# Attention stage reworked: heads in pairs, softmax normalised before the value product, output accumulated transposed in PSUM; SBUF trimmed to pay for one more probability buffer

A Trainium2 kernel in Tile, reviewed for correctness before it was run.

## The reference

~~~python
import jax, jax.numpy as jnp
from jax import lax
import numpy as np
D_MODEL = 1024
BATCH = 1
SEQ = 256
DEPTH = 2
GRID_W = 64
NA_HEADS = 4
NA_HEAD_DIM = 64
NA_KH = 8
NA_KW = 16
NA_QB = 16
MLA_HEADS = 4
MLA_Q_LORA = 256
MLA_KV_LORA = 128
MLA_NOPE = 64
MLA_ROPE = 32
MLA_V = 64
GQA_HEADS = 8
GQA_KV_HEADS = 2
GQA_HEAD_DIM = 64
N_BRANCHES = 3
FFN_HIDDEN = -(-8 * D_MODEL // (3 * 256)) * 256
Q_BLOCK = 128
ROPE_THETA = 10000.0
AXIAL_THETA = 10000.0
NORM_EPS = 1e-6
N_MOD = 6
kernel_name = "hybrid_na_mla_gqa_encoder"
def _in_splits():
    return ([NA_HEADS * NA_HEAD_DIM] * 3
            + [MLA_Q_LORA, MLA_KV_LORA, MLA_ROPE]
            + [GQA_HEADS * GQA_HEAD_DIM, GQA_KV_HEADS * GQA_HEAD_DIM, GQA_KV_HEADS * GQA_HEAD_DIM]
            + [D_MODEL] * N_BRANCHES)
def _in_cols():
    return int(sum(_in_splits()))
def rms_norm(x, g):
    xf = x.astype(jnp.float32)
    y = xf * lax.rsqrt(jnp.mean(xf * xf, axis=-1, keepdims=True) + NORM_EPS)
    return (y * g.astype(jnp.float32)).astype(x.dtype)
def rope(x, pos, theta):
    d = x.shape[-1]
    half = d // 2
    inv_freq = 1.0 / (theta ** (jnp.arange(half, dtype=jnp.float32) / half))
    ang = pos[:, None] * inv_freq[None, :]
    ang = ang.reshape((ang.shape[0],) + (1,) * (x.ndim - 3) + (half,))
    cos, sin = jnp.cos(ang), jnp.sin(ang)
    xf = x.astype(jnp.float32)
    x1, x2 = xf[..., :half], xf[..., half:]
    return jnp.concatenate([x1 * cos - x2 * sin, x2 * cos + x1 * sin], axis=-1).astype(x.dtype)
def axial_rope(x, row, col):
    h = x.shape[-1] // 2
    return jnp.concatenate([rope(x[..., :h], row, AXIAL_THETA), rope(x[..., h:], col, AXIAL_THETA)], axis=-1)
def blocked_attention(q, k, v, scale):
    B, S, KVH, G, dk = q.shape
    dv = v.shape[-1]
    nb = S // Q_BLOCK
    qb = jnp.moveaxis(q.reshape(B, nb, Q_BLOCK, KVH, G, dk), 1, 0)
    def one_block(qi):
        s = jnp.einsum('bqkgd,bskd->bkgqs', qi, k, preferred_element_type=jnp.float32) * scale
        p = jax.nn.softmax(s, axis=-1)
        return jnp.einsum('bkgqs,bskd->bqkgd', p.astype(v.dtype), v)
    o = lax.map(one_block, qb)
    return jnp.moveaxis(o, 0, 1).reshape(B, S, KVH * G * dv)
def neighborhood_attention(q, k, v, rpb):
    B, S, H, d = q.shape
    rows = S // GRID_W
    kh = min(NA_KH, rows)
    kw = NA_KW
    n_cb = GRID_W // NA_QB
    band = NA_QB + kw
    scale = d ** -0.5
    qg = q.reshape(B, rows, GRID_W, H, d)
    kg = k.reshape(B, rows, GRID_W, H, d)
    vg = v.reshape(B, rows, GRID_W, H, d)
    cb_start = jnp.clip(jnp.arange(n_cb) * NA_QB - kw // 2, 0, GRID_W - band)
    band_cols = cb_start[:, None] + jnp.arange(band)[None, :]
    q_cols = (jnp.arange(n_cb) * NA_QB)[:, None] + jnp.arange(NA_QB)[None, :]
    win_start = jnp.clip(q_cols - kw // 2, 0, GRID_W - kw)
    bc = band_cols[:, None, :]
    col_valid = (bc >= win_start[..., None]) & (bc < win_start[..., None] + kw)
    col_off = jnp.clip(bc - q_cols[..., None], -(kw - 1), kw - 1) + (kw - 1)
    rpb_cols = rpb[:, :, col_off]
    def one_row(r):
        rs = jnp.clip(r - kh // 2, 0, rows - kh)
        k_rows = lax.dynamic_slice_in_dim(kg, rs, kh, axis=1)
        v_rows = lax.dynamic_slice_in_dim(vg, rs, kh, axis=1)
        k_band = k_rows[:, :, band_cols]
        v_band = v_rows[:, :, band_cols]
        q_row = lax.dynamic_index_in_dim(qg, r, axis=1, keepdims=False).reshape(B, n_cb, NA_QB, H, d)
        s = jnp.einsum('bnqhd,bknjhd->bhnqkj', q_row, k_band, preferred_element_type=jnp.float32) * scale
        row_off = rs + jnp.arange(kh) - r + (NA_KH - 1)
        bias = jnp.transpose(rpb_cols[:, row_off], (0, 2, 3, 1, 4))
        s = s + bias[None].astype(jnp.float32)
        s = jnp.where(col_valid[None, None, :, :, None, :], s, -jnp.inf)
        p = jax.nn.softmax(s.reshape(B, H, n_cb, NA_QB, kh * band), axis=-1)
        p = p.reshape(B, H, n_cb, NA_QB, kh, band)
        o = jnp.einsum('bhnqkj,bknjhd->bnqhd', p.astype(v.dtype), v_band)
        return o.reshape(B, GRID_W, H, d)
    out = lax.map(one_row, jnp.arange(rows))
    return jnp.moveaxis(out, 0, 1).reshape(B, S, H * d)
def hybrid_layer(x, c, ada_w, ada_b, norm_mix_g, norm_ffn_g, w_in, na_rpb,
                 mla_q_norm_g, mla_kv_norm_g, mla_w_uq, mla_w_ukv, gqa_q_norm_g, gqa_k_norm_g,
                 w_br_na, w_br_mla, w_br_gqa, w_out, ffn_w_gate_up, ffn_w_down, pos_t, pos_row, pos_col):
    B, S, D = x.shape
    mod = jax.nn.silu(c) @ ada_w + ada_b
    sh_m, sc_m, g_m, sh_f, sc_f, g_f = [m[:, None, :] for m in jnp.split(mod, N_MOD, axis=-1)]
    h = rms_norm(x, norm_mix_g) * (1 + sc_m) + sh_m
    proj = h @ w_in
    idx = [int(i) for i in np.cumsum(_in_splits())[:-1]]
    (qa, ka, va, cq, ckv, kr, qc, kc, vc, ga, gb, gc) = jnp.split(proj, idx, axis=-1)
    o_na = neighborhood_attention(qa.reshape(B, S, NA_HEADS, NA_HEAD_DIM),
                                  ka.reshape(B, S, NA_HEADS, NA_HEAD_DIM),
                                  va.reshape(B, S, NA_HEADS, NA_HEAD_DIM), na_rpb)
    q_b = (rms_norm(cq, mla_q_norm_g) @ mla_w_uq).reshape(B, S, MLA_HEADS, MLA_NOPE + MLA_ROPE)
    q_nope, q_pe = q_b[..., :MLA_NOPE], rope(q_b[..., MLA_NOPE:], pos_t, ROPE_THETA)
    kv_b = (rms_norm(ckv, mla_kv_norm_g) @ mla_w_ukv).reshape(B, S, MLA_HEADS, MLA_NOPE + MLA_V)
    k_nope, v_b = kv_b[..., :MLA_NOPE], kv_b[..., MLA_NOPE:]
    k_pe = jnp.broadcast_to(rope(kr, pos_t, ROPE_THETA)[:, :, None, :], (B, S, MLA_HEADS, MLA_ROPE))
    q_full = jnp.concatenate([q_nope, q_pe], axis=-1)[:, :, :, None, :]
    k_full = jnp.concatenate([k_nope, k_pe], axis=-1)
    o_mla = blocked_attention(q_full, k_full, v_b, (MLA_NOPE + MLA_ROPE) ** -0.5)
    q_c = axial_rope(rms_norm(qc.reshape(B, S, GQA_HEADS, GQA_HEAD_DIM), gqa_q_norm_g), pos_row, pos_col)
    k_c = axial_rope(rms_norm(kc.reshape(B, S, GQA_KV_HEADS, GQA_HEAD_DIM), gqa_k_norm_g), pos_row, pos_col)
    v_c = vc.reshape(B, S, GQA_KV_HEADS, GQA_HEAD_DIM)
    q_c = q_c.reshape(B, S, GQA_KV_HEADS, GQA_HEADS // GQA_KV_HEADS, GQA_HEAD_DIM)
    o_gqa = blocked_attention(q_c, k_c, v_c, GQA_HEAD_DIM ** -0.5)
    merged = (jax.nn.sigmoid(ga) * (o_na @ w_br_na)
              + jax.nn.sigmoid(gb) * (o_mla @ w_br_mla)
              + jax.nn.sigmoid(gc) * (o_gqa @ w_br_gqa))
    x = x + g_m * (merged @ w_out)
    h = rms_norm(x, norm_ffn_g) * (1 + sc_f) + sh_f
    gate, up = jnp.split(h @ ffn_w_gate_up, 2, axis=-1)
    x = x + g_f * ((jax.nn.silu(gate) * up) @ ffn_w_down)
    return x
def setup_inputs(seed: int = 0) -> dict:
    key = jax.random.key(seed)
    ks = jax.random.split(key, 24)
    f32 = jnp.float32
    def w(k, shape, fan_in):
        return jax.random.normal(k, shape, f32) * fan_in ** -0.5
    def gain(k, shape):
        return 1.0 + 0.02 * jax.random.normal(k, shape, f32)
    L, D = DEPTH, D_MODEL
    return {
        "x": jax.random.normal(ks[0], (BATCH, SEQ, D), f32),
        "c": jax.random.normal(ks[1], (BATCH, D), f32),
        "ada_w": w(ks[2], (L, D, N_MOD * D), D),
        "ada_b": 0.02 * jax.random.normal(ks[3], (L, N_MOD * D), f32),
        "norm_mix_g": gain(ks[4], (L, D)),
        "norm_ffn_g": gain(ks[5], (L, D)),
        "w_in": w(ks[6], (L, D, _in_cols()), D),
        "na_rpb": 0.1 * jax.random.normal(ks[7], (L, NA_HEADS, 2 * NA_KH - 1, 2 * NA_KW - 1), f32),
        "mla_q_norm_g": gain(ks[8], (L, MLA_Q_LORA)),
        "mla_kv_norm_g": gain(ks[9], (L, MLA_KV_LORA)),
        "mla_w_uq": w(ks[10], (L, MLA_Q_LORA, MLA_HEADS * (MLA_NOPE + MLA_ROPE)), MLA_Q_LORA),
        "mla_w_ukv": w(ks[11], (L, MLA_KV_LORA, MLA_HEADS * (MLA_NOPE + MLA_V)), MLA_KV_LORA),
        "gqa_q_norm_g": gain(ks[12], (L, GQA_HEAD_DIM)),
        "gqa_k_norm_g": gain(ks[13], (L, GQA_HEAD_DIM)),
        "w_br_na": w(ks[14], (L, NA_HEADS * NA_HEAD_DIM, D), NA_HEADS * NA_HEAD_DIM),
        "w_br_mla": w(ks[15], (L, MLA_HEADS * MLA_V, D), MLA_HEADS * MLA_V),
        "w_br_gqa": w(ks[16], (L, GQA_HEADS * GQA_HEAD_DIM, D), GQA_HEADS * GQA_HEAD_DIM),
        "w_out": w(ks[17], (L, D, D), D),
        "ffn_w_gate_up": w(ks[18], (L, D, 2 * FFN_HIDDEN), D),
        "ffn_w_down": w(ks[19], (L, FFN_HIDDEN, D), FFN_HIDDEN),
        "final_norm_g": gain(ks[20], (D,)),
    }
def reference(x, c, ada_w, ada_b, norm_mix_g, norm_ffn_g, w_in, na_rpb, mla_q_norm_g, mla_kv_norm_g,
              mla_w_uq, mla_w_ukv, gqa_q_norm_g, gqa_k_norm_g, w_br_na, w_br_mla, w_br_gqa, w_out,
              ffn_w_gate_up, ffn_w_down, final_norm_g):
    S = x.shape[1]
    t = jnp.arange(S, dtype=jnp.int32)
    pos_t = t.astype(jnp.float32)
    pos_row = (t // GRID_W).astype(jnp.float32)
    pos_col = (t % GRID_W).astype(jnp.float32)
    for l in range(DEPTH):
        x = hybrid_layer(x, c, ada_w[l], ada_b[l], norm_mix_g[l], norm_ffn_g[l], w_in[l], na_rpb[l],
                         mla_q_norm_g[l], mla_kv_norm_g[l], mla_w_uq[l], mla_w_ukv[l],
                         gqa_q_norm_g[l], gqa_k_norm_g[l], w_br_na[l], w_br_mla[l], w_br_gqa[l], w_out[l],
                         ffn_w_gate_up[l], ffn_w_down[l], pos_t, pos_row, pos_col)
    return rms_norm(x, final_norm_g)
_drawn_inputs = setup_inputs
def setup_inputs(seed=0):
    import zlib
    import numpy as np
    out = dict(_drawn_inputs(seed))
    spreads = {}
    factors = {'norm_mix_g': 6.47,
     'norm_ffn_g': 3.02,
     'na_rpb': 4.574,
     'mla_q_norm_g': 8.0,
     'mla_kv_norm_g': 8.0,
     'gqa_q_norm_g': 8.0,
     'gqa_k_norm_g': 8.0,
     'final_norm_g': 2.969}
    for name, (base, spread) in spreads.items():
        noise = np.random.default_rng([zlib.crc32(name.encode()), seed]).standard_normal(out[name].shape)
        drawn = base * np.exp(spread * noise) if base else spread * noise
        out[name] = __import__('jax').numpy.asarray(drawn.astype(out[name].dtype))
    for name, factor in factors.items():
        out[name] = (out[name] * factor).astype(out[name].dtype)
    return out
~~~

## The kernel before

This version passed the check below.

Parts that the change does not touch are left out, as marked.

~~~python
from contextlib import ExitStack
import numpy as np
import concourse.bass as bass
import concourse.tile as tile
from concourse import mybir
from concourse._compat import with_exitstack
F32 = mybir.dt.float32
F32R = mybir.dt.float32r
AF = mybir.ActivationFunctionType
ALU = mybir.AluOpType
AX = mybir.AxisListType
P = 128
L = 2
S = 256
D = 1024
NT = S // P
KC = D // P
W = 64
EPS = 1e-6
NEG = -3.0e38
FF = 2816
FFC = FF // P
LAG = 4
DC = 9
DEF = 8
DH = 10
DM = 4
SD = 2
DO = 2
DG = 4
DN = 4
@with_exitstack
def encoder_kernel(ctx: ExitStack, tc: tile.TileContext, x, consts, cols, rows, ada_b, rpb, ada_w, w_in,
                   w_uq, w_ukv, w_na, w_mla, w_gqa, w_out, w_gu, w_dn, fng, out):
    nc = tc.nc
    cpool = ctx.enter_context(tc.tile_pool(name="cpool", bufs=1))
    act = ctx.enter_context(tc.tile_pool(name="act", bufs=2))
    rawp = ctx.enter_context(tc.tile_pool(name="rawp", bufs=5))
    spl = ctx.enter_context(tc.tile_pool(name="spl", bufs=7))
    s4p = ctx.enter_context(tc.tile_pool(name="s4p", bufs=12))
    s2p = ctx.enter_context(tc.tile_pool(name="s2p", bufs=2))
    tmp = ctx.enter_context(tc.tile_pool(name="tmp", bufs=6))
    ppl = ctx.enter_context(tc.tile_pool(name="ppl", bufs=5))
    modp = ctx.enter_context(tc.tile_pool(name="modp", bufs=2))
    smp = ctx.enter_context(tc.tile_pool(name="smp", bufs=4))
    psmm = ctx.enter_context(tc.tile_pool(name="psmm", bufs=4, space=bass.MemoryType.PSUM))
    pstp = ctx.enter_context(tc.tile_pool(name="pstp", bufs=3, space=bass.MemoryType.PSUM))
    pso = ctx.enter_context(tc.tile_pool(name="pso", bufs=1, space=bass.MemoryType.PSUM))
    uid = [0]
    def nm(s):
        uid[0] += 1
        return f"{s}_{uid[0]}"
    def t4(shape, dtype=F32):
        return s4p.tile(shape, dtype, tag="s4", name=nm("s4"))
    def t2(shape, dtype=F32):
        return tmp.tile(shape, dtype, tag="tm", name=nm("tm"))
    def sm(n):
        return smp.tile([P, n], F32, tag=f"sm{n}", name=nm("sm"))
    def tpb():
        return pstp.tile([P, 512], F32, tag="tp", name=nm("tp"))
    x_sb = cpool.tile([P, NT, D], F32, name="x_sb")
    NCOL = cols.shape[1]
    cols_sb = cpool.tile([P, NCOL], F32, name="cols_sb")
    nc.sync.dma_start(cols_sb, cols)
    NCON = consts.shape[1]
    con = cpool.tile([P, NCON], F32, name="con")
    nc.sync.dma_start(con, consts)
    o = 0
    axC = con[:, o:o + 128].rearrange("p (t d) -> p t d", t=NT); o += 128
    axS = con[:, o:o + 128].rearrange("p (t d) -> p t d", t=NT); o += 128
    mlC = con[:, o:o + 64].rearrange("p (t d) -> p t d", t=NT); o += 64
    mlS = con[:, o:o + 64].rearrange("p (t d) -> p t d", t=NT); o += 64
    mask = con[:, o:o + 64]; o += 64
    ident = con[:, o:o + P]; o += P
    ones = cpool.tile([P, 1], F32, name="ones")
    nc.vector.memset(ones, 1.0)
    onesr = cpool.tile([P, P], F32R, name="onesr")
    nc.vector.tensor_copy(onesr, ones.to_broadcast([P, P]))
    nhalf = cpool.tile([P, 8], F32, name="nhalf")
    nc.vector.memset(nhalf, -0.5)
    sc = cpool.tile([P, KC], F32, name="sc")
    nc.scalar.activation(sc, cols_sb[:, 0:KC], AF.Silu)
    def colp(l, kind, j0, n):
        base = KC + l * 64 + {"b": 0, "gm": 48, "gf": 56}[kind]
        return cols_sb[:, base + j0: base + j0 + n]
    def rstd_of(ms, n):
        r = sm(n)
        nc.gpsimd.tensor_tensor(out=r, in0=ms, in1=nhalf[:, 0:n], op=ALU.pow)
        return r
    mods = {}
    def col_mod(l, m, j0, n, acc):
        if (l, m) not in mods:
            mods[(l, m)] = modp.tile([P, KC], F32, tag=f"c{m}", name=nm("cm"))
        dst = mods[(l, m)][:, j0:j0 + n]
        ps = tpb()
        pv = ps.rearrange("p (j q) -> p j q", j=4)
        for j in range(n):
            nc.tensor.transpose(pv[:, j, :], acc[:, j * P:(j + 1) * P], ident)
        red = sm(4)[:, 0:n]
        nc.vector.tensor_reduce(out=red, in_=pv[:, 0:n, :], op=ALU.add, axis=AX.X)
        bcol = colp(l, "b", m * KC + j0, n)
        if m in (1, 4):
            r2 = sm(4)[:, 0:n]
            nc.vector.tensor_tensor(out=r2, in0=red, in1=bcol, op=ALU.add)
            g = colp(l, "gm" if m == 1 else "gf", j0, n)
            nc.vector.scalar_tensor_tensor(out=dst, in0=r2, scalar=1.0, in1=g, op0=ALU.add, op1=ALU.mult)
        else:
            nc.vector.tensor_tensor(out=dst, in0=red, in1=bcol, op=ALU.add)
    def ada_acc(acc, raw, kc0, nk):
        for j in range(nk):
            kc = kc0 + j
            if kc == 0:
                nc.vector.tensor_scalar_mul(acc, raw[:, j, :], sc[:, 0:1])
            else:
                nc.vector.scalar_tensor_tensor(out=acc, in0=raw[:, j, :], scalar=sc[:, kc:kc + 1], in1=acc,
                                               op0=ALU.mult, op1=ALU.add)
    def ada_quarter_load(l, m, q, u):
        c0 = m * D + q * 256
        raw = t4([P, 4, 256])
        nc.sync.dma_start(raw, ada_w[l, u * 512:(u + 1) * 512, c0:c0 + 256].rearrange("(k p) n -> p k n", p=P))
        return raw
    def ada_quarter_dve(l, ms, q, raws):
        accs = {m: modp.tile([P, 512], F32, tag="acc", name=nm("acc"))[:, 0:256] for m in ms}
# ... lines 124 to 128 left out
    def ada_quarter_pe(l, m, q, raws):
        if (l, m) not in mods:
            mods[(l, m)] = modp.tile([P, KC], F32, tag=f"c{m}", name=nm("cm"))
        ps = tpb()
        for kc in range(KC):
            nc.tensor.matmul(ps[0:1, 0:256], sc[:, kc:kc + 1], raws[(m, kc // 4)][:, kc % 4, :], start=(kc == 0),
                             stop=(kc == KC - 1))
        row = t2([1, 256])
        nc.scalar.copy(row, ps[0:1, 0:256])
        pc = tpb()
        for j in range(2):
            nc.tensor.matmul(pc[:, j:j + 1], row[0:1, j * P:(j + 1) * P], ones[0:1, 0:1], start=True, stop=True)
        nc.vector.tensor_tensor(out=mods[(l, m)][:, q * 2:q * 2 + 2], in0=pc[:, 0:2],
                                in1=colp(l, "b", m * KC + q * 2, 2), op=ALU.add)
    def ada_units(l, m, hf, row):
        st = {}
        def unit(u):
            def go():
                if u == 0:
                    st["acc"] = modp.tile([P, 512], F32, tag="acc", name=nm("acc"))
                raw = rawp.tile([P, 2, 512], F32, tag="raw", name=nm("raw"))
# ... lines 150 to 155 left out
        def fin():
# ... lines 157 to 160 left out
            if hf == 0:
                mods[(l, m)] = modp.tile([P, D], F32, tag="G", name=nm("G"), bufs=1)
# ... lines 163 to 166 left out
            split_to(ah, al, acc)
            def b_():
                ps = tpb()
                nc.tensor.matmul(ps, onesr, ah, start=True, stop=False)
# ... lines 171 to 174 left out
    def act_tiles():
        return (act.tile([P, KC, S], F32R, tag="hi", name=nm("hi")),
                act.tile([P, KC, S], F32R, tag="lo", name=nm("lo")))
    def split_to(hi_ap, lo_ap, src):
        nc.scalar.copy(hi_ap, src)
        nc.vector.tensor_tensor(out=lo_ap, in0=src, in1=hi_ap.bitcast(F32), op=ALU.subtract)
# ... lines 181 to 208 left out
    def norm(t, ss, A, B, hT):
        r = x_rstd(t, ss)
        xs = [x_scaled(t, r, hf) for hf in range(2)]
        def b_():
            for hf in range(2):
                modulate(t, hf * 4, 4, transposed(xs[hf]), A, B, hT)
        later(DN, b_)
    items = []
    state = {}
    def add(srcs, nk, n, mm, post=None, pre=()):
        items.append(dict(srcs=srcs, nk=nk, n=n, mm=mm, post=post, pre=list(pre)))
        return items[-1]
    def load_split(it):
        nk, n = it["nk"], it["n"]
        raw = rawp.tile([P, 2, 512], F32, tag="raw", name=nm("raw"))
        c = 0
        for src in it["srcs"]:
            w = src.shape[1]
            nc.sync.dma_start(raw[:, 0:nk, c:c + w], src.rearrange("(k p) n -> p k n", p=P))
            c += w
        if it.get("native"):
            it["w"] = raw
            return
        hi = spl.tile([P, 2, 512], F32R, tag="whi", name=nm("whi"))
        lo = spl.tile([P, 2, 512], F32R, tag="wlo", name=nm("wlo"))
        split_to(hi[:, 0:nk, 0:n], lo[:, 0:nk, 0:n], raw[:, 0:nk, 0:n])
        it["w"] = (hi, lo)
    def group(units_src, nkc, n, lhs, post, kc0=0, pres=None):
        ps = {}
        nu = (nkc + 1) // 2
        for u in range(nu):
            nk = min(2, nkc - 2 * u)
            def mm(t, it, u=u, nk=nk):
                if u == 0:
                    ps[t] = psmm.tile([P, 512], F32, tag="mm", name=nm("mm"))
                if it.get("native"):
                    for j in range(nk):
                        kc = 2 * u + j
                        nc.tensor.matmul(ps[t][:, 0:n], state["hF"][kc // 4][:, kc % 4, t * P:(t + 1) * P],
                                         it["w"][:, j, 0:n], start=(kc == 0), stop=(kc == nkc - 1))
                    return
                hi, lo = it["w"]
                for j in range(nk):
                    kc = 2 * u + j
                    first, last = kc == 0, kc == nkc - 1
                    nc.tensor.matmul(ps[t][:, 0:n], lhs(t, 0, kc), hi[:, j, 0:n], start=first, stop=False)
                    nc.tensor.matmul(ps[t][:, 0:n], lhs(t, 0, kc), lo[:, j, 0:n], start=False, stop=False)
                    nc.tensor.matmul(ps[t][:, 0:n], lhs(t, 1, kc), hi[:, j, 0:n], start=False, stop=last)
            pf = None
            if u == nu - 1:
                pf = lambda t: post(t, ps[t])
            add(units_src(u), nk, n, mm, pf)
    def lhs_of(T, off=0):
        return lambda t, part, kc: T[part][:, off + kc, t * P:(t + 1) * P]
    def kslice(w2d, c0, n):
        return lambda u: [w2d[u * 256:(u + 1) * 256, c0:c0 + n]]
    side = {}
    flush = set()
    cur = [0]
    deferred = []
    def later(k, fn):
        deferred.append((cur[0] + k, fn))
    def run_due(now):
        due = [f for d, f in deferred if d <= now]
        deferred[:] = [(d, f) for d, f in deferred if d > now]
        for f in due:
            f()
    def at(i, fn):
        side.setdefault(i, []).append(fn)
    ssn = {}
    def new_ss(key):
        ssn[key] = {t: smp.tile([P, 2], F32, tag="ss", name=nm("ss")) for t in range(NT)}
        return ssn[key]
    def layer(l):
        st = state.setdefault(l, {})
        if "hT" not in st:
            st["hT"] = None
        i0 = len(items)
        def params():
            rw = cpool.tile([P, 512], F32, tag="rw", name=nm("rw"))
            nc.sync.dma_start(rw, rows[l].partition_broadcast(P))
            st["rw"] = rw
            for nme, g0 in (("q", 384), ("k", 448)):
                gC = cpool.tile([P, NT, 64], F32, tag=f"gC{nme}", name=nm("gC"))
                gS = cpool.tile([P, NT, 64], F32, tag=f"gS{nme}", name=nm("gS"))
                g = rw[:, g0:g0 + 64]
                nc.gpsimd.tensor_tensor(out=gC, in0=axC, in1=g.unsqueeze(1).to_broadcast([P, NT, 64]), op=ALU.mult)
                gSv = gS.rearrange("p t (a b i) -> p t a b i", a=2, b=2)
                axv = axS.rearrange("p t (a b i) -> p t a b i", a=2, b=2)
                gv = g.rearrange("p (a b i) -> p a b i", a=2, b=2)
                for t in range(NT):
                    for b in range(2):
                        nc.gpsimd.tensor_tensor(out=gSv[:, t, :, b, :], in0=axv[:, t, :, b, :], in1=gv[:, :, 1 - b, :],
                                                op=ALU.mult)
                st["gC" + nme], st["gS" + nme] = gC, gS
            st["kpe"] = cpool.tile([P, NT, 32], F32, tag="kpe", name=nm("kpe"))
            st["rq"] = cpool.tile([P, NT, 8], F32, tag="rq", name=nm("rq"))
        def na_bias():
            st["bias"] = []
            for t in range(NT):
                hk = t4([P, 16, W])
                for r in range(2):
                    base = rpb[l, 2 * t + r]
                    src = bass.AP(tensor=base.tensor, offset=base.offset, ap=[[1, W], [127, 16], [1, W]])
                    nc.sync.dma_start(hk[r * W:(r + 1) * W], src)
                b = t4([P, 16, W])
                rev = bass.AP(tensor=hk.tensor, offset=hk.offset + W - 1, ap=[list(hk.ap[0]), [W, 16], [-1, W]])
                for h in range(4):
                    nc.gpsimd.tensor_tensor(out=b[:, 4 * h:4 * h + 4, :], in0=rev[:, 4 * h:4 * h + 4, :],
                                            in1=mask.unsqueeze(1).to_broadcast([P, 4, W]), op=ALU.add)
                st["bias"].append(b)
        def lazy(key, shape):
            if key not in st:
                st[key] = t4(shape)
            return st[key]
        win = w_in[l]
        def post_g1(t, ps):
            c = t2([P, 416])
            nc.scalar.copy(c, ps[:, 0:416])
            junk = t2([P, 512])
            s = sm(2)
            nc.scalar.activation(junk[:, 0:256], c[:, 0:256], AF.Square, scale=1.0 / 16.0, accum_out=s[:, 0:1])
            nc.scalar.activation(junk[:, 256:384], c[:, 256:384], AF.Square, scale=float(128.0 ** -0.5),
                                 accum_out=s[:, 1:2])
            ms = sm(2)
            nc.vector.tensor_scalar_add(ms, s, EPS)
            r = rstd_of(ms, 2)
            rw = st["rw"]
            cn = t2([P, 384])
            nc.vector.scalar_tensor_tensor(out=cn[:, 0:256], in0=c[:, 0:256], scalar=r[:, 0:1], in1=rw[:, 0:256],
                                           op0=ALU.mult, op1=ALU.mult)
            nc.vector.scalar_tensor_tensor(out=cn[:, 256:384], in0=c[:, 256:384], scalar=r[:, 1:2], in1=rw[:, 256:384],
                                           op0=ALU.mult, op1=ALU.mult)
            def b_():
                tpt = tpb()
                tv = tpt.rearrange("p (j q) -> p j q", j=4)
                for j in range(3):
                    nc.tensor.transpose(tv[:, j, :], cn[:, j * P:(j + 1) * P], ident)
                cT = t4([P, 2, 3, P], F32R)
                st.setdefault("cT", {})[t] = cT
                split_to(cT[:, 0], cT[:, 1], tv[:, 0:3, :])
                kr = c[:, 384:416]
                kpe = st["kpe"][:, t, :]
                a = sm(32)
                nc.gpsimd.tensor_tensor(out=a, in0=kr, in1=mlC[:, t, :], op=ALU.mult)
                b = sm(32)
                for h in range(2):
                    nc.gpsimd.tensor_tensor(out=b[:, h * 16:(h + 1) * 16], in0=kr[:, (1 - h) * 16:(2 - h) * 16],
                                            in1=mlS[:, t, h * 16:(h + 1) * 16], op=ALU.mult)
                nc.gpsimd.tensor_tensor(out=kpe, in0=a, in1=b, op=ALU.add)
            later(DC, b_)
        def post_ga(t, ps):
            q = t2([P, 512])
            nc.scalar.copy(q, ps)
            def b_():
                tpt = tpb()
                tv = tpt.rearrange("p (j q) -> p j q", j=4)
                for j in range(4):
                    nc.tensor.transpose(tv[:, j, :], q[:, j * P:(j + 1) * P], ident)
                nc.scalar.copy(lazy("qkT", [P, 4, S])[:, :, t * P:(t + 1) * P], tv)
            later(DEF, b_)
        def rope64(dst, tmpv, xin, C, Sg, H):
            xv = xin.rearrange("p (h d) -> p h d", h=H)
            nc.vector.tensor_tensor(out=dst.rearrange("p (h d) -> p h d", h=H), in0=xv,
                                    in1=C.unsqueeze(1).to_broadcast([P, H, 64]), op=ALU.mult)
            x5 = xin.rearrange("p (h a b i) -> p h a b i", h=H, a=2, b=2)
            t5 = tmpv.rearrange("p (h a b i) -> p h a b i", h=H, a=2, b=2)
            s4 = Sg.rearrange("p (a b i) -> p a b i", a=2, b=2)
            for b in range(2):
                nc.vector.tensor_tensor(out=t5[:, :, :, b, :], in0=x5[:, :, :, 1 - b, :],
                                        in1=s4[:, :, b, :].unsqueeze(1).to_broadcast([P, H, 2, 16]), op=ALU.mult)
            nc.vector.tensor_tensor(out=dst, in0=dst, in1=tmpv, op=ALU.add)
        def post_gc(t, ps):
            g = lazy("gcv", [P, NT, 512])[:, t, :]
            nc.scalar.copy(g, ps)
            k = g[:, 256:384]
            junk = t2([P, 512])
            nc.scalar.activation(junk[:, 0:128], k, AF.Square, scale=0.125)
            ssk = sm(2)
            nc.vector.tensor_reduce(out=ssk, in_=junk[:, 0:128].rearrange("p (h d) -> p h d", h=2), op=ALU.add, axis=AX.X)
            ms = sm(2)
            nc.vector.tensor_scalar_add(ms, ssk, EPS)
            r = rstd_of(ms, 2)
            rt = t2([P, 512])
            rope64(rt[:, 0:128], rt[:, 128:256], k, st["gCk"][:, t, :], st["gSk"][:, t, :], 2)
            kd = rt[:, 256:512].rearrange("p (h u d) -> p h u d", h=2, u=2)
            for u in range(2):
                nc.vector.tensor_tensor(out=kd[:, :, u, :], in0=rt[:, 0:128].rearrange("p (h d) -> p h d", h=2),
                                        in1=r.unsqueeze(2).to_broadcast([P, 2, 64]), op=ALU.mult)
            def b_():
                tpt = tpb()
                tv = tpt.rearrange("p (j q) -> p j q", j=4)
                for j in range(2):
                    nc.tensor.transpose(tv[:, j, :], rt[:, 256 + j * P:256 + (j + 1) * P], ident)
                if t == 0:
                    st["kcT"] = s2p.tile([P, 2, S], F32, tag="s2", name=nm("kcT"))
                nc.scalar.copy(st["kcT"][:, :, t * P:(t + 1) * P], tv[:, 0:2, :])
            later(DEF, b_)
        def post_gd(t, ps):
            q = t2([P, 512])
            nc.scalar.copy(q, ps)
            a = t2([P, 512])
            nc.scalar.activation(a, q, AF.Square, scale=0.125)
            ssq = sm(8)
            nc.vector.tensor_reduce(out=ssq, in_=a.rearrange("p (h d) -> p h d", h=8), op=ALU.add, axis=AX.X)
            ms = sm(8)
            nc.vector.tensor_scalar_add(ms, ssq, EPS)
            r = rstd_of(ms, 8)
            nc.gpsimd.tensor_scalar_mul(st["rq"][:, t, :], r, 0.125)
            rt = t2([P, 512])
            rope64(rt, a, q, st["gCq"][:, t, :], st["gSq"][:, t, :], 8)
            def b_():
                tpt = tpb()
                tv = tpt.rearrange("p (j q) -> p j q", j=4)
# ... lines 423 to 425 left out
            later(DEF, b_)
        def heads_T(src, dst, t):
            tpt = tpb()
            tv = tpt.rearrange("p (j q) -> p j q", j=4)
            for h in range(4):
                nc.tensor.transpose(tv[0:96, h, :], src[:, h * 96:(h + 1) * 96], ident)
            nc.scalar.copy(dst[0:96, :, t * P:(t + 1) * P], tv[0:96, :, :])
        def post_uq(t, ps):
            q = t2([P, 384])
            nc.scalar.copy(q, ps[:, 0:384])
            qv = q.rearrange("p (h d) -> p h d", h=4)
            pe = qv[:, :, 64:96]
            a = t2([P, 2, 4, 32])
            nc.vector.tensor_tensor(out=a[:, 0], in0=pe, in1=mlC[:, t, :].unsqueeze(1).to_broadcast([P, 4, 32]),
                                    op=ALU.mult)
            for b in range(2):
                nc.vector.tensor_tensor(out=a[:, 1, :, b * 16:(b + 1) * 16], in0=pe[:, :, (1 - b) * 16:(2 - b) * 16],
                                        in1=mlS[:, t, b * 16:(b + 1) * 16].unsqueeze(1).to_broadcast([P, 4, 16]),
                                        op=ALU.mult)
            nc.vector.tensor_tensor(out=pe, in0=a[:, 0], in1=a[:, 1], op=ALU.add)
            later(DEF, lambda: heads_T(q, lazy("qmT", [P, 4, S]), t))
        def post_ukv(t, ps):
            pv = ps.rearrange("p (h u d) -> p h u d", h=4, u=2)
            if t == 0:
                st["vb"] = s2p.tile([P, NT, 256], F32, tag="s2", name=nm("vb"))
            k = t2([P, 384])
            kv = k.rearrange("p (h d) -> p h d", h=4)
            nc.scalar.copy(st["vb"][:, t, :].rearrange("p (h d) -> p h d", h=4), pv[:, :, 1, :])
            nc.scalar.copy(kv[:, :, 0:64], pv[:, :, 0, :])
            nc.vector.tensor_copy(kv[:, :, 64:96], st["kpe"][:, t, :].unsqueeze(1).to_broadcast([P, 4, 32]))
            later(DEF, lambda: heads_T(k, lazy("kmT", [P, 4, S]), t))
        hlhs = lambda t, part, kc: st["hT"][part][:, kc, t * P:(t + 1) * P]
        clhs = lambda off: (lambda t, part, kc: st["cT"][t][:, part, off + kc, :])
        group(kslice(win, 768, 416), 8, 416, hlhs, post_g1)
        group(kslice(win, 0, 512), 8, 512, hlhs, post_ga)
        iGC = len(items)
        group(lambda u: [win[u * 256:(u + 1) * 256, 512:768], win[u * 256:(u + 1) * 256, 1696:1952]], 8, 512, hlhs,
              post_gc)
        if l == 0:
            a, b = items[i0:i0 + 4], items[i0 + 4:i0 + 8]
            items[i0:i0 + 8] = [v for ab in zip(a, b) for v in ab]
            for v in items[i0:i0 + 8]:
                v["native"] = True
        group(lambda u: [w_uq[l]], 2, 384, clhs(0), post_uq)
        group(lambda u: [w_ukv[l]], 1, 512, clhs(2), post_ukv)
        iGD = len(items)
        group(kslice(win, 1184, 512), 8, 512, hlhs, post_gd)
        iG = len(items)
        st["gate"] = {}
        def post_gate(gi):
            def f(t, ps):
                if t == 0:
                    st["gate"][gi] = t4([P, NT, 512])
                nc.scalar.activation(st["gate"][gi][:, t, :], ps, AF.Tanh, scale=0.5)
            return f
        for gi in range(6):
            group(kslice(win, 1952 + gi * 512, 512), 8, 512, hlhs, post_gate(gi))
        iB = len(items)
        def scores(branch, hs):
            ops = []
            for h in hs:
                if branch == "mla":
                    q = lambda t, h=h: st["qmT"][0:96, h, t * P:(t + 1) * P]
                    k = st["kmT"][0:96, h, :]
                else:
                    rows_ = slice((h % 2) * 64, (h % 2) * 64 + 64)
                    src, kk = ("qkT", st["qkT"][rows_, 2 + h // 2, :]) if branch == "na" else \
                        ("qcT", st["kcT"][rows_, h // 4, :])
                    q = lambda t, h=h, rows_=rows_, src=src: st[src][rows_, h // 2, t * P:(t + 1) * P]
                    k = kk
                sv = tpb().rearrange("p (t k) -> p t k", t=NT)
                ops.append((q, k, sv))
            for t in range(NT):
                for q, k, sv in ops:
                    nc.tensor.matmul(sv[:, t, :], q(t), k, start=True, stop=True)
            return [sv for _, _, sv in ops]
        def softmax(branch, h, sv, d):
            hs = h % 4
            pt = ppl.tile([P, NT, S], F32, tag="pp", name=nm("P"))
            src = sv
            if branch == "na":
                for t in range(NT):
                    nc.vector.scalar_tensor_tensor(
                        out=pt[:, t, :], in0=sv[:, t, :], scalar=0.125,
                        in1=st["bias"][t].rearrange("p (h r) c -> p h (r c)", h=4)[:, h, :],
                        op0=ALU.mult, op1=ALU.add)
                src = pt
            mx = sm(2)
            nc.vector.tensor_reduce(out=mx, in_=src, op=ALU.max, axis=AX.X, negate=True)
            scale = [1.0, 1.0]
            nb = mx
            if branch == "mla":
                scale = [float(96.0 ** -0.5)] * 2
                nb = sm(2)
                nc.vector.tensor_scalar_mul(nb, mx, scale[0])
            elif branch == "gqa":
                scale = [st["rq"][:, t, h:h + 1] for t in range(NT)]
                nb = sm(2)
                nc.vector.tensor_tensor(out=nb, in0=mx, in1=st["rq"][:, :, h], op=ALU.mult)
            if hs == 0:
                st["rs"] = smp.tile([P, NT, 4], F32, tag="rs", name=nm("rs"))
            d["rs"] = st["rs"]
            for t in range(NT):
                nc.scalar.activation(pt[:, t, :], src[:, t, :], AF.Exp, bias=nb[:, t:t + 1], scale=scale[t],
                                     accum_out=d["rs"][:, t, hs:hs + 1])
            d["pt"] = pt
        def attn_heads(branch, heads):
            ds = {h: {} for h in heads}
            def s1():
                for h, sv in zip(heads, scores(branch, heads)):
                    softmax(branch, h, sv, ds[h])
            def s2(h):
                d = ds[h]
                tp_ = tpb()
                tv = tp_.rearrange("p (k q) -> p k q", k=NT)
                for k in range(NT):
                    for t in range(NT):
                        nc.tensor.transpose(tv[:, k, t * P:(t + 1) * P], d["pt"][:, t, k * P:(k + 1) * P], ident)
                ptT = ppl.tile([P, NT, S], F32, tag="pp", name=nm("PT"))
                if h % 2 == 0:
                    nc.vector.tensor_copy(ptT, tv)
                else:
                    nc.scalar.copy(ptT, tv)
                d["ptT"] = ptT
            def s3(h):
                d = ds[h]
                hs = h % 4
                ptT = d["ptT"]
                if hs == 0:
                    st["o"] = pso.tile([P, 512], F32, tag="o", name=nm("o"))
                ov = st["o"].rearrange("p (t h d) -> p t h d", t=NT, h=4)
                for t in range(NT):
                    for k in range(NT):
                        if branch == "na":
                            v = st["gcv"][:, k, h * 64:(h + 1) * 64]
                        elif branch == "mla":
                            v = st["vb"][:, k, h * 64:(h + 1) * 64]
                        else:
                            v = st["gcv"][:, k, 384 + (h // 4) * 64:384 + (h // 4 + 1) * 64]
                        nc.tensor.matmul(ov[:, t, hs, :], ptT[:, k, t * P:(t + 1) * P], v, start=(k == 0),
                                         stop=(k == NT - 1))
                if hs == 3:
                    rc = smp.tile([P, NT, 4], F32, tag="rc", name=nm("rc"))
                    nc.vector.reciprocal(rc, d["rs"])
                    on = t2([P, 512])
                    nv = on.rearrange("p (t h d) -> p t h d", t=NT, h=4)
                    nc.vector.tensor_tensor(out=nv, in0=ov, in1=rc.unsqueeze(3).to_broadcast([P, NT, 4, 64]), op=ALU.mult)
                    if st.get("oT") is None:
                        st["oT"] = act_tiles()
                    def b_():
                        tp2 = tpb()
                        t2v = tp2.rearrange("p (j q) -> p j q", j=2)
                        for j in range(2):
                            for t in range(NT):
                                nc.tensor.transpose(t2v[:, j, t * P:(t + 1) * P],
                                                    on[:, t * 256 + j * P:t * 256 + (j + 1) * P], ident)
                        c0 = {"na": 0, "mla": 2, "gqa": 4 + 2 * (h // 4)}[branch]
                        split_to(st["oT"][0][:, c0:c0 + 2, :], st["oT"][1][:, c0:c0 + 2, :], t2v)
                    later(DO, b_)
            return [(s1 if i == 0 else None, lambda h=h: s2(h), lambda h=h: s3(h)) for i, h in enumerate(heads)]
        tasks = []
        for h in range(0, 4, 2):
            tasks += attn_heads("na", (h, h + 1))
        for h in range(4):
            tasks += attn_heads("mla", (h,))
        for h in range(0, 8, 2):
            tasks += attn_heads("gqa", (h, h + 1))
        s = iG
        span = (iB - 2) - s
        seq = []
        for i in range(len(tasks) + 2):
            for stage in range(3):
                if 0 <= i - stage < len(tasks):
                    seq.append(tasks[i - stage][stage])
        for i, f in enumerate(seq):
            if f is not None:
                at(s + (i * span) // len(seq), f)
        flush.add(i0)
        at(i0, params)
        at(i0 + 8, na_bias)
        st["m"] = {}
        def post_br(bi, cg):
            def f(t, ps):
                g = st["gate"][bi * 2 + cg][:, t, :]
                if bi == 0:
                    m = t2([P, 512])
                    st["m"][t] = m
                    nc.vector.scalar_tensor_tensor(out=m, in0=g, scalar=1.0, in1=ps, op0=ALU.add, op1=ALU.mult)
                    return
                m = st["m"][t]
                y = t2([P, 512])
                nc.vector.scalar_tensor_tensor(out=y, in0=g, scalar=1.0, in1=ps, op0=ALU.add, op1=ALU.mult)
                nc.gpsimd.tensor_tensor(out=m, in0=m, in1=y, op=ALU.add)
                if bi == 2:
                    if st.get("mT") is None:
                        st["mT"] = act_tiles()
                    def b_():
                        tpt = tpb()
                        tv = tpt.rearrange("p (j q) -> p j q", j=4)
                        for j in range(4):
                            nc.tensor.transpose(tv[:, j, :], m[:, j * P:(j + 1) * P], ident)
                        hi = st["mT"][0][:, cg * 4:cg * 4 + 4, t * P:(t + 1) * P]
                        lo = st["mT"][1][:, cg * 4:cg * 4 + 4, t * P:(t + 1) * P]
                        nc.scalar.mul(hi, tv, 0.5)
                        nc.vector.scalar_tensor_tensor(out=lo, in0=tv, scalar=0.5, in1=hi.bitcast(F32), op0=ALU.mult,
                                                       op1=ALU.subtract)
                    later(DM, b_)
            return f
        olhs = lambda off: (lambda t, part, kc: st["oT"][part][:, off + kc, t * P:(t + 1) * P])
        for cg in range(2):
            for bi, (wt, nk, off) in enumerate(((w_na[l], 2, 0), (w_mla[l], 2, 2), (w_gqa[l], 4, 4))):
                group(kslice(wt, cg * 512, 512), nk, 512, olhs(off), post_br(bi, cg))
        iO = len(items)
        flush.add(iO)
        def post_res(key, m, after, half=None):
            def f_(cg):
                def f(t, ps):
                    G = mods[(l, m)][:, cg * 512:(cg + 1) * 512]
                    xa = x_sb[:, t, cg * 512:(cg + 1) * 512]
                    y = t2([P, 512])
                    nc.vector.tensor_tensor(out=y, in0=ps, in1=G, op=ALU.mult)
                    nc.vector.tensor_tensor(out=xa, in0=xa, in1=y, op=ALU.add)
                    if key not in ssn:
                        new_ss(key)
                    sumsq(t, cg, ssn[key][t])
                    if cg == 1:
                        after(t)
# ... lines 653 to 656 left out
        def after_mix(t):
            if t == 0:
                st["h2T"] = act_tiles()
            norm(t, ssn[(l, "f")][t], mods[(l, 4)], mods[(l, 3)], st["h2T"])
        mlhs = lambda t, part, kc: st["mT"][part][:, kc, t * P:(t + 1) * P]
        pr = post_res((l, "f"), 2, after_mix)
        for cg in range(2):
# ... lines 664 to 669 left out
        def hid_out(gi, n, t, sgv, up):
            hd = t2([P, 512])
            nc.vector.tensor_tensor(out=hd[:, 0:n], in0=sgv, in1=up, op=ALU.mult)
            nj = n // P
            def b_():
                tpt = tpb()
                tv = tpt.rearrange("p (j q) -> p j q", j=4)
# ... lines 677 to 717 left out
        def half_ffn(t):
            if l + 1 == L:
                xg = ppl.tile([P, 512], F32, tag="pp", name=nm("xg"))
# ... lines 721 to 749 left out
    def first_a():
# ... lines 751 to 756 left out
        for t in range(NT):
# ... lines 758 to 760 left out
            for hf in range(2):
                xT0[(t, hf)] = ppl.tile([P, 4, P], F32, tag="pp", name=nm("xT"))
                nc.scalar.copy(xT0[(t, hf)], transposed(x_scaled(t, r, hf)))
        state[0]["hT"] = act_tiles()
    def first_q(q):
# ... lines 766 to 772 left out
        if q % 2 == 0:
            state.setdefault("hF", []).append(spl.tile([P, 4, S], F32, tag="wlo" if q else "whi", name=nm("hF")))
# ... lines 775 to 853 left out
def kernel(**inputs):
# ... lines 855 to 858 left out
    for name, arr in _layout(inputs):
        arr = np.ascontiguousarray(arr)
        arrays[f"in_{name}_dram"] = arr
        args.append(nc.dram_tensor(f"in_{name}_dram", arr.shape, mybir.dt.from_np(arr.dtype), kind="ExternalInput").ap())
    args.append(nc.dram_tensor("out_0_dram", (S, D), F32, kind="ExternalOutput").ap())
# ... lines 864 to 868 left out
~~~

## The change

The attention stage now runs every branch in head pairs. Each probability tile is normalised in SBUF right after the exponentials, and the value matmul takes `v` as the stationary operand. The attention output therefore lands in PSUM already transposed, two heads stacked on partitions 0–63 and 64–127, and goes straight into the split `oT` tiles without the old output transposes. A sixth `pp` buffer covers the deeper pipeline; its space comes from a broadcast ones column, a narrower `rw`, and scratch moved into the `tmp` pool.

~~~diff
--- before.py
+++ after.py
@@ -25,9 +25,8 @@
 DEF = 8
 DH = 10
 DM = 4
 SD = 2
-DO = 2
 DG = 4
 DN = 4
 @with_exitstack
 def encoder_kernel(ctx: ExitStack, tc: tile.TileContext, x, consts, cols, rows, ada_b, rpb, ada_w, w_in,
@@ -39,9 +38,9 @@
     spl = ctx.enter_context(tc.tile_pool(name="spl", bufs=7))
     s4p = ctx.enter_context(tc.tile_pool(name="s4p", bufs=12))
     s2p = ctx.enter_context(tc.tile_pool(name="s2p", bufs=2))
     tmp = ctx.enter_context(tc.tile_pool(name="tmp", bufs=6))
-    ppl = ctx.enter_context(tc.tile_pool(name="ppl", bufs=5))
+    ppl = ctx.enter_context(tc.tile_pool(name="ppl", bufs=6))
     modp = ctx.enter_context(tc.tile_pool(name="modp", bufs=2))
     smp = ctx.enter_context(tc.tile_pool(name="smp", bufs=4))
     psmm = ctx.enter_context(tc.tile_pool(name="psmm", bufs=4, space=bass.MemoryType.PSUM))
     pstp = ctx.enter_context(tc.tile_pool(name="pstp", bufs=3, space=bass.MemoryType.PSUM))
@@ -73,10 +72,11 @@
     mask = con[:, o:o + 64]; o += 64
     ident = con[:, o:o + P]; o += P
     ones = cpool.tile([P, 1], F32, name="ones")
     nc.vector.memset(ones, 1.0)
-    onesr = cpool.tile([P, P], F32R, name="onesr")
-    nc.vector.tensor_copy(onesr, ones.to_broadcast([P, P]))
+    ones1 = cpool.tile([P, 2], F32R, name="ones1")
+    nc.vector.tensor_copy(ones1, ones.to_broadcast([P, 2]))
+    onesr = ones1[:, 0:1].to_broadcast([P, P])
     nhalf = cpool.tile([P, 8], F32, name="nhalf")
     nc.vector.memset(nhalf, -0.5)
     sc = cpool.tile([P, KC], F32, name="sc")
     nc.scalar.activation(sc, cols_sb[:, 0:KC], AF.Silu)
@@ -284,15 +284,17 @@
         if "hT" not in st:
             st["hT"] = None
         i0 = len(items)
         def params():
-            rw = cpool.tile([P, 512], F32, tag="rw", name=nm("rw"))
-            nc.sync.dma_start(rw, rows[l].partition_broadcast(P))
+            rw = cpool.tile([P, 384], F32, tag="rw", name=nm("rw"))
+            nc.sync.dma_start(rw, rows[l, 0:384].partition_broadcast(P))
             st["rw"] = rw
-            for nme, g0 in (("q", 384), ("k", 448)):
+            gg = t2([P, 128])
+            nc.sync.dma_start(gg, rows[l, 384:512].partition_broadcast(P))
+            for nme, g0 in (("q", 0), ("k", 64)):
                 gC = cpool.tile([P, NT, 64], F32, tag=f"gC{nme}", name=nm("gC"))
                 gS = cpool.tile([P, NT, 64], F32, tag=f"gS{nme}", name=nm("gS"))
-                g = rw[:, g0:g0 + 64]
+                g = gg[:, g0:g0 + 64]
                 nc.gpsimd.tensor_tensor(out=gC, in0=axC, in1=g.unsqueeze(1).to_broadcast([P, NT, 64]), op=ALU.mult)
                 gSv = gS.rearrange("p t (a b i) -> p t a b i", a=2, b=2)
                 axv = axS.rearrange("p t (a b i) -> p t a b i", a=2, b=2)
                 gv = g.rearrange("p (a b i) -> p a b i", a=2, b=2)
@@ -348,11 +350,11 @@
                 st.setdefault("cT", {})[t] = cT
                 split_to(cT[:, 0], cT[:, 1], tv[:, 0:3, :])
                 kr = c[:, 384:416]
                 kpe = st["kpe"][:, t, :]
-                a = sm(32)
+                ab = t2([P, 2, 32])
+                a, b = ab[:, 0], ab[:, 1]
                 nc.gpsimd.tensor_tensor(out=a, in0=kr, in1=mlC[:, t, :], op=ALU.mult)
-                b = sm(32)
                 for h in range(2):
                     nc.gpsimd.tensor_tensor(out=b[:, h * 16:(h + 1) * 16], in0=kr[:, (1 - h) * 16:(2 - h) * 16],
                                             in1=mlS[:, t, h * 16:(h + 1) * 16], op=ALU.mult)
                 nc.gpsimd.tensor_tensor(out=kpe, in0=a, in1=b, op=ALU.add)
@@ -488,20 +490,17 @@
                     q = lambda t, h=h: st["qmT"][0:96, h, t * P:(t + 1) * P]
                     k = st["kmT"][0:96, h, :]
                 else:
                     rows_ = slice((h % 2) * 64, (h % 2) * 64 + 64)
-                    src, kk = ("qkT", st["qkT"][rows_, 2 + h // 2, :]) if branch == "na" else \
+                    src, k = ("qkT", st["qkT"][rows_, 2 + h // 2, :]) if branch == "na" else \
                         ("qcT", st["kcT"][rows_, h // 4, :])
                     q = lambda t, h=h, rows_=rows_, src=src: st[src][rows_, h // 2, t * P:(t + 1) * P]
-                    k = kk
-                sv = tpb().rearrange("p (t k) -> p t k", t=NT)
-                ops.append((q, k, sv))
+                ops.append((q, k, tpb().rearrange("p (t k) -> p t k", t=NT)))
             for t in range(NT):
                 for q, k, sv in ops:
                     nc.tensor.matmul(sv[:, t, :], q(t), k, start=True, stop=True)
             return [sv for _, _, sv in ops]
-        def softmax(branch, h, sv, d):
-            hs = h % 4
+        def softmax(branch, h, sv):
             pt = ppl.tile([P, NT, S], F32, tag="pp", name=nm("P"))
             src = sv
             if branch == "na":
                 for t in range(NT):
@@ -521,86 +520,66 @@
             elif branch == "gqa":
                 scale = [st["rq"][:, t, h:h + 1] for t in range(NT)]
                 nb = sm(2)
                 nc.vector.tensor_tensor(out=nb, in0=mx, in1=st["rq"][:, :, h], op=ALU.mult)
-            if hs == 0:
-                st["rs"] = smp.tile([P, NT, 4], F32, tag="rs", name=nm("rs"))
-            d["rs"] = st["rs"]
+            rs = sm(2)
             for t in range(NT):
                 nc.scalar.activation(pt[:, t, :], src[:, t, :], AF.Exp, bias=nb[:, t:t + 1], scale=scale[t],
-                                     accum_out=d["rs"][:, t, hs:hs + 1])
-            d["pt"] = pt
-        def attn_heads(branch, heads):
-            ds = {h: {} for h in heads}
+                                     accum_out=rs[:, t:t + 1])
+            rc = sm(2)
+            nc.vector.reciprocal(rc, rs)
+            for t in range(NT):
+                nc.scalar.activation(pt[:, t, :], pt[:, t, :], AF.Copy, scale=rc[:, t:t + 1])
+            return pt
+        def attn_pair(branch, h0):
+            pts, ptTs = [], [None, None]
             def s1():
-                for h, sv in zip(heads, scores(branch, heads)):
-                    softmax(branch, h, sv, ds[h])
-            def s2(h):
-                d = ds[h]
-                tp_ = tpb()
-                tv = tp_.rearrange("p (k q) -> p k q", k=NT)
+                svs = scores(branch, (h0, h0 + 1))
+                for i in range(2):
+                    pts.append(softmax(branch, h0 + i, svs[i]))
+            def s2(i):
+                tv = tpb().rearrange("p (k q) -> p k q", k=NT)
                 for k in range(NT):
                     for t in range(NT):
-                        nc.tensor.transpose(tv[:, k, t * P:(t + 1) * P], d["pt"][:, t, k * P:(k + 1) * P], ident)
-                ptT = ppl.tile([P, NT, S], F32, tag="pp", name=nm("PT"))
-                if h % 2 == 0:
-                    nc.vector.tensor_copy(ptT, tv)
+                        nc.tensor.transpose(tv[:, k, t * P:(t + 1) * P], pts[i][:, t, k * P:(k + 1) * P], ident)
+                ptTs[i] = ppl.tile([P, NT, S], F32, tag="pp", name=nm("PT"))
+                if i == 0:
+                    nc.vector.tensor_copy(ptTs[i], tv)
                 else:
-                    nc.scalar.copy(ptT, tv)
-                d["ptT"] = ptT
-            def s3(h):
-                d = ds[h]
-                hs = h % 4
-                ptT = d["ptT"]
-                if hs == 0:
-                    st["o"] = pso.tile([P, 512], F32, tag="o", name=nm("o"))
-                ov = st["o"].rearrange("p (t h d) -> p t h d", t=NT, h=4)
-                for t in range(NT):
-                    for k in range(NT):
+                    nc.scalar.copy(ptTs[i], tv)
+            def s3():
+                j = (h0 % 4) // 2
+                if j == 0:
+                    st["o"] = pso.tile([P, 2, S], F32, tag="o", name=nm("o"))
+                ov = st["o"]
+                for k in range(NT):
+                    for i in range(2):
+                        h = h0 + i
                         if branch == "na":
                             v = st["gcv"][:, k, h * 64:(h + 1) * 64]
                         elif branch == "mla":
                             v = st["vb"][:, k, h * 64:(h + 1) * 64]
                         else:
                             v = st["gcv"][:, k, 384 + (h // 4) * 64:384 + (h // 4 + 1) * 64]
-                        nc.tensor.matmul(ov[:, t, hs, :], ptT[:, k, t * P:(t + 1) * P], v, start=(k == 0),
+                        nc.tensor.matmul(ov[i * 64:(i + 1) * 64, j, :], v, ptTs[i][:, k, :], start=(k == 0),
                                          stop=(k == NT - 1))
-                if hs == 3:
-                    rc = smp.tile([P, NT, 4], F32, tag="rc", name=nm("rc"))
-                    nc.vector.reciprocal(rc, d["rs"])
-                    on = t2([P, 512])
-                    nv = on.rearrange("p (t h d) -> p t h d", t=NT, h=4)
-                    nc.vector.tensor_tensor(out=nv, in0=ov, in1=rc.unsqueeze(3).to_broadcast([P, NT, 4, 64]), op=ALU.mult)
+                if j == 1:
                     if st.get("oT") is None:
                         st["oT"] = act_tiles()
-                    def b_():
-                        tp2 = tpb()
-                        t2v = tp2.rearrange("p (j q) -> p j q", j=2)
-                        for j in range(2):
-                            for t in range(NT):
-                                nc.tensor.transpose(t2v[:, j, t * P:(t + 1) * P],
-                                                    on[:, t * 256 + j * P:t * 256 + (j + 1) * P], ident)
-                        c0 = {"na": 0, "mla": 2, "gqa": 4 + 2 * (h // 4)}[branch]
-                        split_to(st["oT"][0][:, c0:c0 + 2, :], st["oT"][1][:, c0:c0 + 2, :], t2v)
-                    later(DO, b_)
-            return [(s1 if i == 0 else None, lambda h=h: s2(h), lambda h=h: s3(h)) for i, h in enumerate(heads)]
-        tasks = []
-        for h in range(0, 4, 2):
-            tasks += attn_heads("na", (h, h + 1))
-        for h in range(4):
-            tasks += attn_heads("mla", (h,))
-        for h in range(0, 8, 2):
-            tasks += attn_heads("gqa", (h, h + 1))
+                    c0 = {"na": 0, "mla": 2, "gqa": 4 + 2 * (h0 // 4)}[branch]
+                    split_to(st["oT"][0][:, c0:c0 + 2, :], st["oT"][1][:, c0:c0 + 2, :], ov)
+            return [s1, s3, lambda: s2(0), lambda: s2(1)]
+        pairs = []
+        for br in ("na", "mla", "gqa"):
+            pairs += [attn_pair(br, h) for h in range(0, 8 if br == "gqa" else 4, 2)]
         s = iG
         span = (iB - 2) - s
         seq = []
-        for i in range(len(tasks) + 2):
-            for stage in range(3):
-                if 0 <= i - stage < len(tasks):
-                    seq.append(tasks[i - stage][stage])
-        for i, f in enumerate(seq):
-            if f is not None:
-                at(s + (i * span) // len(seq), f)
+        for p, tasks in enumerate(pairs):
+            seq += [(4 * (p + d) + o, f) for (d, o), f in zip(((0, 0), (2, 1), (1, 2), (1, 3)), tasks)]
+        nseq = max(k for k, _ in seq) + 1
+        for k, f in sorted(seq, key=lambda v: v[0]):
+            at(s + (k * span) // nseq, f)
         flush.add(i0)
         at(i0, params)
         at(i0 + 8, na_bias)
         st["m"] = {}
~~~

## The check

The check is the build for the chip, then a run in the instruction-level simulator with its race detector on. The run must end, and the outputs must be finite and agree with the reference within bounds. The ways it can end:

A. it passes
B. a data race: two accesses to the same memory (SBUF, PSUM or DRAM) that nothing orders, a PSUM bank conflict among them
C. a semaphore race: a wait that different increments can meet, or an increment or clear that is not ordered with a wait and can change what the wait sees
D. deadlock or hang: instructions wait on each other for ever, whether the build finds the cycle, the simulator stops, or the run times out
E. NaN or inf turns up in an output or on the way
F. wrong values: finite, but they differ from the reference by more than the check allows
G. a read of memory that was never written or still holds another tile's data, or an access out of bounds
H. the build refuses the kernel: no space, an operand or instruction that the hardware rules do not allow, or a check of the builder such as low-precision accumulation
I. the chip stops the program with an error

## The review, before the run

**Order of stages.** With `(0,0),(2,1),(1,2),(1,3)` zipped onto `[s1, s3, s2(0), s2(1)]`, pair p gets s1 at 4p, its two s2 at 4p+6 and 4p+7, and s3 at 4p+9. The keys are distinct and sorted, so producers always precede consumers. The last key is 37 and `nseq` is 38. `span` is 22, so the last s3 runs at iG+21, before the branch projections read `oT`. The first MLA and GQA scores fall at iG+4 and iG+9, the same items as before.

**`pp` slots (6).** The peak is at s1 of pair p+2. Live there are two `pt` of pair p+1, two `ptT` of pair p and two new `pt`: exactly 6. s3 of pair p then frees two. In s2 the transposes of `pts[i]` precede the first write of `ptTs[i]`, so nothing exceeds 6. Five would not have been enough.

**`tm` slots (6).** `gg` lives only inside `params`. The tight place is `ab` in the deferred half of `post_g1`. There `c0, cn0, c1, cn1, q0, q1` can all be live. The transposes of `cn0` come before the first write of `ab`, so `cn0` can be released first. The old `on` tile is gone.

**Small tiles.** In softmax `mx, nb, rs, rc` are at most four `sm2` tiles, each dead before the call ends. `pstp` holds two score tiles only inside s1, with 3 buffers.

**PSUM `o`.** `[P, 2, S]` fp32 is one bank, and the pools total 4+3+1 = 8 banks. With k outer and i inner, two accumulation groups are open at once in this bank. They write `ov[i * 64:(i + 1) * 64, j, :]`, which is quadrants 0–1 and 2–3. The Trainium skill's PSUM page says a start clears bits only over the bank in the quadrants written, so neither group disturbs the other. The j=1 start clears bits over the finished j=0 columns but leaves their data; the old code relied on the same property. With one `o` buffer, the next branch waits for both `split_to` reads.

**Layout.** `ptT` is [key, q], and `v` as lhsT gives [d, q]. Row i*64+d of chunk j is model column (2j+i)*64+d, which matches `c0 + j`. For GQA, h0=2 and h0=6 give c0=4 and 6. `split_to` has one PSUM input on VectorE.

**Numerics.** Rows are scaled by 1/sum before the product rather than after it, all in fp32. `AF.Copy` with a per-partition `scale` in place is an ordinary activation.

**Operands.** The value matmul is plain F32, K=128, M=64, with output starting at partition 64. That is a legal column tile, and it is not F32R. `onesr` is now a step-0 F32R stationary AP. Its source is written as F32R by `tensor_copy`, so rounding is kept. This form is new here and is the main build question.

**Space.** Visible tiles before the change sum to about 212.2 kB per partition, counting 32-byte padding. The budget is about 208 KiB. The change adds 2048 B and saves about 480 (`onesr`), 512 (`rw`), 512 (`sm32`) and 256 (`rs`, `rc`). The net is about +288 B, which fits narrowly unless omitted code holds a further cpool tile.

**Names.** The removed `DO`, `hs` and `d` have no remaining use in the visible code, and the lambdas bind constants.

Least trusted: the broadcast F32R stationary operand together with the narrow SBUF margin, both build questions. Next is the pair of groups open in one bank.

A 78%, B 2%, C 1%, D 4%, E 1%, F 4%, G 1%, H 8%, I 1%

Forecast: A

## The result

The version passed the check. It also gave the right result on a Trainium2 chip.

## An earlier try

An earlier version of this change read memory that it had not written, or went out of bounds:

~~~text
RuntimeError: Attempt to read data for sbuf tensor s4_179_731 (id: 161) accessed memory that's potentially conflicting with
  - s4_79_357 (line 53, id: 76)
~~~

From that version to this one:

~~~diff
--- before.py
+++ after.py
@@ -568,27 +568,23 @@
                     c0 = {"na": 0, "mla": 2, "gqa": 4 + 2 * (h0 // 4)}[branch]
                     split_to(st["oT"][0][:, c0:c0 + 2, :], st["oT"][1][:, c0:c0 + 2, :], ov)
             return [s1, s3, lambda: s2(0), lambda: s2(1)]
         pairs = []
         for br in ("na", "mla", "gqa"):
             pairs += [attn_pair(br, h) for h in range(0, 8 if br == "gqa" else 4, 2)]
         s = iG
         span = (iB - 2) - s
         seq = []
-        for p in range(len(pairs) + 2):
-            if p < len(pairs):
-                seq.append(pairs[p][0])
-            if p >= 2:
-                seq.append(pairs[p - 2][1])
-            if 1 <= p <= len(pairs):
-                seq += pairs[p - 1][2:]
-        for i, f in enumerate(seq):
-            at(s + (i * span) // len(seq), f)
+        for p, tasks in enumerate(pairs):
+            seq += [(4 * (p + d) + o, f) for (d, o), f in zip(((0, 0), (2, 1), (1, 2), (1, 3)), tasks)]
+        nseq = max(k for k, _ in seq) + 1
+        for k, f in sorted(seq, key=lambda v: v[0]):
+            at(s + (k * span) // nseq, f)
         flush.add(i0)
         at(i0, params)
         at(i0 + 8, na_bias)
         st["m"] = {}
         def post_br(bi, cg):
             def f(t, ps):
                 g = st["gate"][bi * 2 + cg][:, t, :]
                 if bi == 0:
                     m = t2([P, 512])
~~~

## Which parts matter

Each of these was run through the same check:

- the change without its part at lines 43 to 78 (from `ppl = ctx.enter_context(tc.tile_pool(name="ppl", bufs=5))`) of the kernel before: passed the check
- the change without its part at lines 288 to 354 (from `rw = cpool.tile([P, 512], F32, tag="rw", name=nm("rw"))`) of the kernel before: was refused by the build ("ValueError: Not enough space for pool "smp" with 1.125 kb per partition, max_allocated=0 in MemoryType.SB. There was 0.375 kb per partition left /   Pool allocated at kernel.py:44 /   line 842, in kernel: encoder_kernel(tc, *args)")

## Why

**Schedule.** Tile gives a read only the writers traced before it, so the item at which each closure runs decides correctness. MLA scores read `st["qmT"]` and `st["kmT"]`, filled half by half after `later(DEF, ...)`. GQA scores read `qcT`, also filled in a deferred step.

There are 24 gate items, so `span` is 22. Before the change the first MLA and GQA scores were entries 9 and 21 of 48, which gives iG+4 and iG+9. The passing version gives them keys 8 and 16 of 38: `8*22//38` is 4 and `16*22//38` is 9, the same items.

The earlier try packed the same closures into 32 entries. Those two scores became entries 4 and 12, so iG+2 and iG+8. It failed on an `s4` tile whose memory still conflicted with an older `s4` tile.

The `ukv` item is i0+13 and iG is i0+18. If `cur` is the item index, `kmT` is due at iG+3, after iG+2. The only difference between the two versions is the schedule, so the schedule is the cause. A half-written tile would give this message, while a missing key would raise a Python error, so the keys existed when the scores were traced. Which tile it was, and how the left-out main loop advances `cur`, is not settled.

**SBUF space.** Without the part that narrows `rw` and moves the rope scratch into `tmp`, the build refused: `smp` wanted 1.125 kb and 0.375 kb was left. Narrowing `rw` returns 0.5 kb. Dropping `sm(32)` takes 4 × 128 B = 0.5 kb from `smp`. That leaves 0.875 kb for 0.625 kb, a spare of 0.25 kb, if no left-out line uses the `sm32` tag. By this count the old 512 B `onesr` beside six `pp` buffers would not fit (not run).

**`pp` slots.** In code order six tiles are live at s1 of pair p+2. Five also pass: the run without the part at lines 43 to 78 had `bufs=5` and the old `onesr`. The sixth tile's first write, on ScalarE, comes earlier in the code. The s3 matmuls that release `ptTs` of pair p come later, on TensorE. The writer waits for s3, but s3 needs nothing from that writer, nor any later `pp` tile, so no cycle forms. Six buffers are room for overlap, not a condition of correctness.

**Two open groups in `o`.** The loop `for k` outside `for i` keeps two groups open in one bank. They write `ov[i * 64:(i + 1) * 64, j, :]`, so partitions 0–63 and 64–127. The Trainium skill's page "PSUM — Partial Sum Buffer" says a start clears bits over the bank only in the quadrants written. Had both heads shared partitions and differed only in columns, the second start would have cleared the first group's bits. The first group's k=1 matmul would then overwrite its k=0 partial sum (not run).

**Normalisation and layout.** Queries now lie on the free axis of `ov`, so a per-partition reciprocal can no longer be applied after the product. The code scales `pt[:, t, :]` by `rc[:, t:t + 1]` while queries are still on partitions. Row i*64+d of chunk j is model column (2j+i)*64+d, the row order in which `w_na` and its peers are sliced.

**`onesr`.** The step-0 F32R stationary view passed in this version, and the full `[P, P]` tile passed in the run that kept it.

## On a chip

A simulator pass alone does not show how the silicon treats the two groups open in one bank and the step-0 F32R stationary operand. The result states that this version also gave the right result on a Trainium2 chip, which covers both for that run. Nothing shown gives timing, so any gain from the sixth `pp` buffer or the dropped transposes is open.

## The review in hindsight

The forecast was right. The step that carried most weight was placing the first scores: "The first MLA and GQA scores fall at iG+4 and iG+9, the same items as before." The earlier try, whose schedule put them at iG+2 and iG+8, failed. An earlier statement, "so producers always precede consumers", is proved there only within a pair. The producers outside the pair, such as `heads_T` and the `qcT` transposes, are covered by the comparison with the old version.

One statement was wrong: "Five would not have been enough." The run with `bufs=5` passed. The review counted live tiles in code order and did not ask whether the release depends on the waiting writer. The s3 matmuls run on TensorE and need none of the new `pt` tiles, which the code shows.

The space count was sound. Its warning of a narrow margin agrees with the refused run, from which a spare of about 0.25 kb follows. The PSUM quadrant argument was also the right one.

## What to carry to other kernels

When closures are spread over a schedule by position, recompute the slot at which each consumer lands and compare it with the delayed producers outside its own group; shortening the list can move consumers whose own code did not change. A live count above `bufs` is not by itself a fault: trace whether the release depends on the waiting writer, directly or through a later tile of the same tag or another slot that is waiting. When a buffer is added near the SBUF limit, add up every saving that pays for it: here, leaving out the part that narrows `rw` and drops `sm(32)` was enough for a refusal. Two accumulation groups open at once in one PSUM bank must not both begin with a start in the same 32-partition quadrant.
